# Row-wise infinity norm: new tail split, first block moved to the end rows, results regrouped into three stores

A Trainium2 kernel in Tile, reviewed for correctness before it was run.

## The reference

~~~python
import numpy as np
def setup_inputs():
    rows = 8192
    cols = 8192
    return {
        "x": np.random.randn(rows, cols).astype(np.float32),
    }
def reference(
    x: np.ndarray,
) -> np.ndarray:
    return np.linalg.norm(x, ord=np.inf, axis=1)
import numpy as _np_drawn
_drawn = setup_inputs
def setup_inputs():
    _np_drawn.random.seed(21931611)
    return _drawn()
~~~

## The kernel before

This version passed the check below.

~~~python
import copy
import logging
logging.getLogger("concourse").setLevel(logging.ERROR)
from contextlib import ExitStack
import concourse.bass as bass
import concourse.tile as tile
from concourse import bass_utils, mybir
from concourse._compat import with_exitstack
F32 = mybir.dt.float32
X = mybir.AxisListType.X
HEAD, STEP = 32, 8
TAIL = [
    (0, 16384), (16384, 16384), (32768, 16384), (49152, 16384),
    (65536, 14720), (80256, 13184), (93440, 11776), (105216, 10496),
    (115712, 9344), (125056, 8448), (133504, 7552), (141056, 6656),
    (147712, 6016), (153728, 5376), (159104, 4736), (163840, 4224),
    (168064, 3840), (171904, 3328), (175232, 3072), (178304, 2688),
    (188416, 2304), (180992, 2176), (190720, 2048), (183168, 1792),
    (192768, 1536), (184960, 1408), (194304, 1280), (186368, 1152),
    (195584, 1024), (187520, 896),
]
def start_first_load_early(nc):
    sp = mybir.EngineType.SP
    first, *rest = nc.main_func.blocks
    for block in rest:
        insts = block.instructions
        for i, ins in enumerate(insts):
            if ins.engine == sp and type(ins).__name__ == "InstDMACopy":
                assert not ins.sync_info.on_wait
                moved = insts[i]
                block.instructions = insts[:i] + insts[i + 1 :]
                head = first.instructions
                at = next(k for k, h in enumerate(head) if h.engine == sp)
                first.instructions = head[:at] + [moved] + head[at:]
                return
def clear_range(nc, clear, first, last):
    instr = list(clear.instr)
    assert instr[13:15] == [clear.ant_dict["range_first"], clear.ant_dict["range_last"]]
    instr[13:15] = [first, last]
    return mybir.InstISA(
        isa_opcode=clear.isa_opcode,
        instr=instr,
        op_name=clear.op_name,
        ant_dict=clear.ant_dict | {"range_first": first, "range_last": last},
        ant_isa_is_sequencer_only=clear.ant_isa_is_sequencer_only,
        verify=clear.verify,
        name=nc.get_next_instruction_name(),
        engine=clear.engine,
        ins=[],
        outs=[],
    )
def finish_on_pool(nc):
    sp, pool = mybir.EngineType.SP, mybir.EngineType.Pool
    body, end = nc.main_func.blocks[-2:]
    last_store = [
        i
        for i in body.instructions
        if i.engine == sp and type(i).__name__ == "InstDMACopy"
    ][-1]
    lane = last_store.sync_info.on_update[0].id
    insts = end.instructions
    src = next(i for i in insts if i.engine == sp)
    assert type(src).__name__ == "InstDrain" and not src.sync_info.on_update
    at = next(k for k, i in enumerate(insts) if type(i).__name__ == "InstISA")
    drain, clear = insts[at - 1], insts[at]
    assert drain.engine == clear.engine == pool
    assert type(drain).__name__ == "InstDrain"
    assert not (drain.sync_info and drain.sync_info.on_wait)
    met = {}
    for i in body.instructions:
        for s in i.sync_info.on_wait if i.sync_info else []:
            met[s.id] = max(met.get(s.id, 0), s.wait_value)
    waits = [s for s in src.sync_info.on_wait if met.get(s.id, 0) < s.wait_value]
    last = [s for s in waits if s.id == lane]
    others = [s for s in waits if s.id != lane]
    assert len(last) == 1 and clear.ant_dict["mode"] == 1
    def wait(waits, updates):
        return mybir.InstEventSemaphore(
            name=nc.get_next_instruction_name(),
            engine=pool,
            ins=[],
            outs=[],
            sync_info=mybir.SyncInfo(on_wait=waits, on_update=updates),
        )
    lo, hi = clear.ant_dict["range_first"], clear.ant_dict["range_last"]
    tail = [wait([s], []) for s in others]
    for a, b in ((lo, lane - 1), (lane + 1, hi)):
        if a <= b:
            tail.append(clear_range(nc, clear, a, b))
    reset = mybir.SyncUpdate(
        sync_type="semaphore",
        id=lane,
        ant_name=last[0].ant_name,
        update_mode="sem-sub-imm",
        update_value=last[0].wait_value,
    )
    tail.append(wait(last, [reset]))
    end.instructions = [i for i in insts[: at - 1] if i.name != src.name] + tail
def rewait(i, waits):
    return copy.replace(
        i,
        sync_info=mybir.SyncInfo(
            on_wait=waits, on_update=list(i.sync_info.on_update)
        ),
    )
def drop_implied_waits(nc):
    sp, dve = mybir.EngineType.SP, mybir.EngineType.DVE
    body = nc.main_func.blocks[-2]
    insts = list(body.instructions)
    counter, seen, upto = None, {}, []
    for i in insts:
        if i.engine != dve or i.sync_info is None:
            continue
        for s in i.sync_info.on_wait:
            assert s.sync_type == "semaphore" and s.wait_mode == "sem-ge-imm"
            seen[s.id] = max(seen.get(s.id, 0), s.wait_value)
        for s in i.sync_info.on_update:
            assert s.update_mode in ("sem-inc", "sem-add-imm")
            assert counter in (None, s.id)
            counter = s.id
            upto += [dict(seen)] * s.update_value
    behind, total = {}, {}
    for n, i in enumerate(insts):
        if i.sync_info is None:
            continue
        waits = i.sync_info.on_wait
        own = max([s.wait_value for s in waits if s.id == counter], default=0)
        if type(i).__name__ == "InstDMACopy":
            (up,) = i.sync_info.on_update
            total[up.id] = total.get(up.id, 0) + up.update_value
            behind[up.id, total[up.id]] = own
            if i.engine == sp and own and len(waits) > 1:
                known = upto[own - 1]
                insts[n] = rewait(
                    i,
                    [
                        s
                        for s in waits
                        if s.id == counter or s.wait_value > known.get(s.id, 0)
                    ],
                )
        elif i.engine == dve and own and len(waits) > 1:
            past = max(behind.get((s.id, s.wait_value), 0) for s in waits)
            if past >= own:
                insts[n] = rewait(i, [s for s in waits if s.id != counter])
            else:
                insts[n] = rewait(
                    i, sorted(waits, key=lambda s: s.id == counter)
                )
    body.instructions = insts
def open_without_vector(nc):
    dve, pool = mybir.EngineType.DVE, mybir.EngineType.Pool
    main = nc.main_func.blocks[0]
    out = []
    for i in main.instructions:
        kind = type(i).__name__
        if i.engine == dve and kind in ("InstDrain", "InstEventSemaphore"):
            continue
        if i.engine == pool and kind == "InstEventSemaphore":
            waits = [
                copy.replace(s, wait_value=s.wait_value - 1)
                for s in i.sync_info.on_wait
            ]
            updates = [
                copy.replace(s, update_value=s.update_value - 1)
                for s in i.sync_info.on_update
            ]
            assert all(s.update_value == 3 for s in updates)
            i = copy.replace(
                i, sync_info=mybir.SyncInfo(on_wait=waits, on_update=updates)
            )
        out.append(i)
    main.instructions = out
@with_exitstack
def kernel_body(
    ctx: ExitStack,
    tc: tile.TileContext,
    x: bass.AP,
    out: bass.AP,
    B: int = 2,
    SLOTS: int = 3,
    PAD: int = 128,
    SPARE: int = 7,
):
    nc = tc.nc
    P = nc.NUM_PARTITIONS
    rows, cols = x.shape
    W = B * cols
    R = SLOTS * W + PAD * 4
    n_tail = sum(w for _, w in TAIL) // cols
    met = 0
    for lo, w in sorted(TAIL):
        assert lo == met
        met += w
    assert met == n_tail * cols
    n_bulk_rows = rows // P - n_tail
    assert n_bulk_rows % B == 0
    N = n_bulk_rows // B
    split = n_bulk_rows * P
    x_f = x[: P * B].rearrange("(p b) c -> p (b c)", p=P)
    out_f = out[: P * B].rearrange("(p b) -> p b", p=P)
    x_b = x[P * B : split].rearrange("(p n b) c -> n p (b c)", p=P, b=B)
    out_b = out[P * B : split].rearrange("(p n) -> p n", p=P)
    x_t = x[split:].rearrange("(p t) c -> p (t c)", p=P)
    out_t = out[split:].rearrange("(p t) -> p t", p=P)
    for k in range(SPARE):
        nc.alloc_semaphore(f"spare{k}")
    pool = ctx.enter_context(tc.tile_pool(name="sbuf", bufs=1))
    r_first = pool.tile([P, B], F32)
    r_bulk = pool.tile([P, n_bulk_rows - B], F32)
    r_tail = pool.tile([P, n_tail], F32)
    used = [HEAD, B, n_bulk_rows - B, n_tail]
    gap = -sum(-(-n // STEP) * STEP for n in used) % PAD
    pool.tile([P, gap], F32, name="gap")
    ring = pool.tile([P, R], F32)
    def absmax(o, i):
        return nc.vector.reduce_max(
            out=o, in_=i, axis=X, apply_absolute_value=True
        )
    def after(ins, first, kind):
        info = mybir.DependencyInfo(kind, mybir.DependencyReason.SCHED_ONLY)
        tc.add_manual_dep(ins.ins, first.ins.name, info, reason="order")
    for n in range(N):
        at = n % SLOTS * W
        t = ring[:, at : at + W]
        nc.sync.dma_start(out=t, in_=x_f if n == 0 else x_b[n - 1])
        r = r_first[:] if n == 0 else r_bulk[:, (n - 1) * B : n * B]
        absmax(r, t.rearrange("p (b c) -> p b c", b=B))
    pieces = []
    for j, (at, w) in enumerate(TAIL):
        end = at + w
        while at < end:
            r = at // cols
            to = min(end, (r + 1) * cols)
            pieces.append((j, r, to - at))
            at = to
    of_row = [[k for k, s in enumerate(pieces) if s[1] == r] for r in range(n_tail)]
    here = N % SLOTS * W
    start, slot = [], []
    for j, (_, w) in enumerate(TAIL):
        first = next(s for s in pieces if s[0] == j)
        ks = of_row[first[1]]
        n_part = len(ks) - 1 if pieces[ks[-1]][0] == j else 0
        at = -(-(here + n_part) // PAD) * PAD
        if at + w > R:
            at = -(-n_part // PAD) * PAD
        start.append(at)
        slot.append(at - n_part)
        here = at + w
    for j, (src, w) in enumerate(TAIL):
        at = start[j]
        nc.sync.dma_start(out=ring[:, at : at + w], in_=x_t[:, src : src + w])
        if w == W and src % cols == 0:
            r = src // cols
            absmax(
                r_tail[:, r : r + B],
                ring[:, at : at + w].rearrange("p (b c) -> p b c", b=B),
            )
            continue
        here = [k for k, s in enumerate(pieces) if s[0] == j]
        offs = [at + sum(pieces[i][2] for i in here[:m]) for m in range(len(here))]
        todo = list(zip(here, offs))
        if slot[j] != at:
            todo = todo[1:] + todo[:1]
        for k, lo in todo:
            _, r, n = pieces[k]
            ks = of_row[r]
            if k == ks[-1]:
                frm = slot[j] if len(ks) > 1 else lo
                done = absmax(r_tail[:, r : r + 1], ring[:, frm : lo + n])
            else:
                to = slot[pieces[ks[-1]][0]] + ks.index(k)
                done = absmax(ring[:, to : to + 1], ring[:, lo : lo + n])
        if j == len(TAIL) - 4:
            ins = nc.scalar.dma_start(out=out_b, in_=r_bulk[:])
            after(ins, done, mybir.DependencyClass.Sync)
            ins = nc.scalar.dma_start(out=out_f, in_=r_first[:])
            after(ins, done, mybir.DependencyClass.Sync)
    nc.sync.dma_start(out=out_t, in_=r_tail[:])
    nc.at_finalize(drop_implied_waits)
    nc.at_finalize(start_first_load_early)
    nc.at_finalize(finish_on_pool)
    nc.at_finalize(open_without_vector)
_INS = ['x']
_OUTS = [((8192,), 'float32')]
def kernel(**inputs):
    import numpy as _np
    import concourse.bacc as _bacc
    import concourse.tile as _tile
    from concourse import mybir as _mybir
    from concourse.bass_utils import run_bass_kernel_spmd as _run
    nc = _bacc.Bacc("TRN2", target_bir_lowering=False, num_devices=1)
    arrays, args = {}, []
    for name in _INS:
        a = _np.ascontiguousarray(inputs[name])
        if a.dtype.kind in "iu":
            a = a.astype(_np.int64)
        arrays[f"in_{name}_dram"] = a
        args.append(nc.dram_tensor(f"in_{name}_dram", a.shape, _mybir.dt.from_np(a.dtype), kind="ExternalInput").ap())
    for i, (shape, dtype) in enumerate(_OUTS):
        dt = _mybir.dt.from_np(_np.dtype(dtype))
        args.append(nc.dram_tensor(f"out_{i}_dram", shape, dt, kind="ExternalOutput").ap())
    with _tile.TileContext(nc) as tc:
        kernel_body(tc, *args)
    r = _run(nc, [arrays], core_ids=[0])
    got = tuple(r.results[0][f"out_{i}_dram"] for i in range(len(_OUTS)))
    return got[0]
~~~

## The change

The kernel streams an 8192 by 8192 matrix through a three-slot SBUF ring and takes each row's absolute maximum on the Vector engine. This version retunes the shrinking tail loads. It also takes the first block from the last two rows of each partition's tail, so that the results still missing near the end share one small tile. Finished tail rows leave early on the Activation queue beside the bulk results, and only four columns per partition remain for the last store.

~~~diff
--- before.py
+++ after.py
@@ -9,16 +9,16 @@
 F32 = mybir.dt.float32
 X = mybir.AxisListType.X
 HEAD, STEP = 32, 8
 TAIL = [
-    (0, 16384), (16384, 16384), (32768, 16384), (49152, 16384),
-    (65536, 14720), (80256, 13184), (93440, 11776), (105216, 10496),
-    (115712, 9344), (125056, 8448), (133504, 7552), (141056, 6656),
-    (147712, 6016), (153728, 5376), (159104, 4736), (163840, 4224),
-    (168064, 3840), (171904, 3328), (175232, 3072), (178304, 2688),
-    (188416, 2304), (180992, 2176), (190720, 2048), (183168, 1792),
-    (192768, 1536), (184960, 1408), (194304, 1280), (186368, 1152),
-    (195584, 1024), (187520, 896),
+    (0, 16384), (16384, 16384), (32768, 16384), (49152, 16384), (65536, 13184),
+    (78720, 11392), (90112, 8192), (98304, 8192), (106496, 8192),
+    (114688, 8960), (123648, 7488), (131136, 7488), (138624, 6656),
+    (145280, 5824), (151104, 5184), (156288, 4800), (161088, 4288),
+    (165376, 3840), (169216, 3392), (172608, 3072), (175680, 2752),
+    (178432, 2496), (188416, 2048), (180928, 1984), (190464, 1792),
+    (182912, 1664), (192256, 1472), (184576, 1280), (193728, 1152),
+    (185856, 1088), (194880, 960), (186944, 832), (195840, 768), (187776, 640),
 ]
 def start_first_load_early(nc):
     sp = mybir.EngineType.SP
     first, *rest = nc.main_func.blocks
@@ -179,9 +179,9 @@
     out: bass.AP,
     B: int = 2,
     SLOTS: int = 3,
     PAD: int = 128,
-    SPARE: int = 7,
+    SPARE: int = 12,
 ):
     nc = tc.nc
     P = nc.NUM_PARTITIONS
     rows, cols = x.shape
@@ -192,25 +192,25 @@
     for lo, w in sorted(TAIL):
         assert lo == met
         met += w
     assert met == n_tail * cols
-    n_bulk_rows = rows // P - n_tail
+    n_bulk_rows = rows // P - n_tail - B
     assert n_bulk_rows % B == 0
-    N = n_bulk_rows // B
+    N = n_bulk_rows // B + 1
     split = n_bulk_rows * P
-    x_f = x[: P * B].rearrange("(p b) c -> p (b c)", p=P)
-    out_f = out[: P * B].rearrange("(p b) -> p b", p=P)
-    x_b = x[P * B : split].rearrange("(p n b) c -> n p (b c)", p=P, b=B)
-    out_b = out[P * B : split].rearrange("(p n) -> p n", p=P)
+    x_b = x[:split].rearrange("(p n b) c -> n p (b c)", p=P, b=B)
+    out_b = out[:split].rearrange("(p n) -> p n", p=P)
     x_t = x[split:].rearrange("(p t) c -> p (t c)", p=P)
     out_t = out[split:].rearrange("(p t) -> p t", p=P)
+    x_f = x_t[:, n_tail * cols :]
     for k in range(SPARE):
         nc.alloc_semaphore(f"spare{k}")
     pool = ctx.enter_context(tc.tile_pool(name="sbuf", bufs=1))
-    r_first = pool.tile([P, B], F32)
-    r_bulk = pool.tile([P, n_bulk_rows - B], F32)
-    r_tail = pool.tile([P, n_tail], F32)
-    used = [HEAD, B, n_bulk_rows - B, n_tail]
+    r_bulk = pool.tile([P, n_bulk_rows], F32)
+    n_soon = n_tail - 2
+    r_soon = pool.tile([P, n_soon], F32)
+    r_late = pool.tile([P, 2 + B], F32)
+    used = [HEAD, n_bulk_rows, n_soon, 2 + B]
     gap = -sum(-(-n // STEP) * STEP for n in used) % PAD
     pool.tile([P, gap], F32, name="gap")
     ring = pool.tile([P, R], F32)
     def absmax(o, i):
@@ -223,9 +223,9 @@
     for n in range(N):
         at = n % SLOTS * W
         t = ring[:, at : at + W]
         nc.sync.dma_start(out=t, in_=x_f if n == 0 else x_b[n - 1])
-        r = r_first[:] if n == 0 else r_bulk[:, (n - 1) * B : n * B]
+        r = r_late[:, 2:] if n == 0 else r_bulk[:, (n - 1) * B : n * B]
         absmax(r, t.rearrange("p (b c) -> p b c", b=B))
     pieces = []
     for j, (at, w) in enumerate(TAIL):
         end = at + w
@@ -234,8 +234,12 @@
             to = min(end, (r + 1) * cols)
             pieces.append((j, r, to - at))
             at = to
     of_row = [[k for k, s in enumerate(pieces) if s[1] == r] for r in range(n_tail)]
+    def row_out(r):
+        if r < n_soon:
+            return r_soon[:, r : r + 1]
+        return r_late[:, r - n_soon : r - n_soon + 1]
     here = N % SLOTS * W
     start, slot = [], []
     for j, (_, w) in enumerate(TAIL):
         first = next(s for s in pieces if s[0] == j)
@@ -252,9 +256,9 @@
         nc.sync.dma_start(out=ring[:, at : at + w], in_=x_t[:, src : src + w])
         if w == W and src % cols == 0:
             r = src // cols
             absmax(
-                r_tail[:, r : r + B],
+                r_soon[:, r : r + B],
                 ring[:, at : at + w].rearrange("p (b c) -> p b c", b=B),
             )
             continue
         here = [k for k, s in enumerate(pieces) if s[0] == j]
@@ -266,18 +270,18 @@
             _, r, n = pieces[k]
             ks = of_row[r]
             if k == ks[-1]:
                 frm = slot[j] if len(ks) > 1 else lo
-                done = absmax(r_tail[:, r : r + 1], ring[:, frm : lo + n])
+                done = absmax(row_out(r), ring[:, frm : lo + n])
             else:
                 to = slot[pieces[ks[-1]][0]] + ks.index(k)
                 done = absmax(ring[:, to : to + 1], ring[:, lo : lo + n])
         if j == len(TAIL) - 4:
             ins = nc.scalar.dma_start(out=out_b, in_=r_bulk[:])
             after(ins, done, mybir.DependencyClass.Sync)
-            ins = nc.scalar.dma_start(out=out_f, in_=r_first[:])
+            ins = nc.scalar.dma_start(out=out_t[:, :n_soon], in_=r_soon[:])
             after(ins, done, mybir.DependencyClass.Sync)
-    nc.sync.dma_start(out=out_t, in_=r_tail[:])
+    nc.sync.dma_start(out=out_t[:, n_soon:], in_=r_late[:])
     nc.at_finalize(drop_implied_waits)
     nc.at_finalize(start_first_load_early)
     nc.at_finalize(finish_on_pool)
     nc.at_finalize(open_without_vector)
~~~

## The check

The check is the build for the chip, then a run in the instruction-level simulator with its race detector on. The run must end, and the outputs must be finite and agree with the reference within bounds. The ways it can end:

A. it passes
B. a data race: two accesses to the same memory (SBUF, PSUM or DRAM) that nothing orders, a PSUM bank conflict among them
C. a semaphore race: a wait that different increments can meet, or an increment or clear that is not ordered with a wait and can change what the wait sees
D. deadlock or hang: instructions wait on each other for ever, whether the build finds the cycle, the simulator stops, or the run times out
E. NaN or inf turns up in an output or on the way
F. wrong values: finite, but they differ from the reference by more than the check allows
G. a read of memory that was never written or still holds another tile's data, or an access out of bounds
H. the build refuses the kernel: no space, an operand or instruction that the hardware rules do not allow, or a check of the builder such as low-precision accumulation
I. the chip stops the program with an error

## The review, before the run

**Row mapping.** The sorted `TAIL` is gapless and ends at 195840 + 768 = 196608, so `n_tail` is 24. Then `n_bulk_rows` = 64 - 24 - 2 = 38, `N` = 20 and `split` = 4864, which leaves 3328 = 128 * 26 rows for `x_t`. `x_f = x_t[:, n_tail * cols :]` is [128, 16384], matching the ring slot. `r_late[:, 2:]` holds tail rows 24 and 25. `row_out` puts rows 22 and 23 in columns 0 and 1. So `out_t[:, n_soon:]` = `out_t[:, 22:26]` lines up with the four columns of `r_late`. `x_b` and `out_b` both use p*38 + row. Every output is written once.

**Early store of `r_soon`.** It is issued at `j == len(TAIL) - 4`, which is 30. Row 21 ends inside load 21 (178432..180928), so rows 0 to 21 are complete by then. Tile orders the read after the writes, and `after` adds a dependency on the later reduce. `r_late` is a separate tile, so later reduces do not touch memory that the Activation queue is reading.

**Ring placement, worked out.** The tail starts at 2*W = 32768.
- Loads 0 to 3 start at 32768, 0, 16384, 32768.
- Loads 4 to 8 start at 0, 13312, 24704, 32896, 41088. The last ends at 49280, below R = 49664.
- Load 9 wraps to 0, and load 10 starts at 9088.
- Load 15 ends at 46912, and load 16 wraps to 128 with its two partials at 126 and 127.
- Nothing wraps after that. Load 32 starts at 34944 and load 33 at 35840, ending at 36480.

**Long-lived partials.** Row 22's six partials sit at 35834..35839 and row 23's five at 34939..34943. They are written from loads 21 and 22 onward. No later load covers them: load 31 ends at 34880 and load 32 ends at 35712. The older data there belonged to load 13, whose reduces come earlier. The shorter chains (rows 9, 15 to 21) also land in padding that nothing loads before their final read.

**Uninitialised reads.** Each final reduce reads `ring[:, frm : lo + n]`. The partial count equals `n_part` in every case: row 16 has 2, row 19 has 2, row 20 has 2, row 21 has 3, row 23 has 5, row 22 has 6. Every column read has been written.

**Wait pruning.** `drop_implied_waits` removes a load's lane wait only when the Vector counter it waits on already covers that lane value. It removes a Vector self-wait only when the awaited load was itself issued behind that count. Neither rule depends on the number of tail pieces.

**Semaphores at the end.** There are now 57 loads and stores: 54 loads, two Activation stores and one last store. The Activation stores lie within five positions of the last store, so on eight rotating lanes they do not share its lane. `finish_on_pool` keeps what precedes the Pool drain, apart from the SP drain. It waits for lanes nobody has met, clears around `lane`, then waits and subtracts the same value. Twelve spares only shift ids, far below 256.

**Space.** Small tiles round to 40 + 24 + 8 words, plus `HEAD` 32, giving 104 and a gap of 24, as before. About 199 KB per partition is below the roughly 208 KiB usable that the Trainium skill's SBUF page gives.

**Numerics.** Only absolute values and maxima in fp32, so the result is exact.

**Least trusted place.** `out_t[:, :n_soon]` and `out_t[:, n_soon:]` go out from two queues, interleaved in DRAM with a row pitch of 26. Their bytes are disjoint (88 and 16 per row). An exact detector sees no conflict, and a conservative tracker in Tile would merely add a wait that `drop_implied_waits` keeps, because Vector never waits on that Activation lane. Only a detector coarser than Tile's tracking would object. The rewritten tail clear is second, but its logic is unchanged.

Chances: A 86%, B 4%, C 3%, D 2%, E 0.5%, F 1.5%, G 1%, H 1.5%, I 0.5%.

Forecast: A

## The result

The version passed the check. It also gave the right result on a Trainium2 chip.

## Which parts matter

Each of these was run through the same check:

- the change without its part at lines 13 to 20 (from `(0, 16384), (16384, 16384), (32768, 16384), (49152, 16384),`) of the kernel before: passed the check
- the change without its part at lines 183 to 206 (from `SPARE: int = 7,`) of the kernel before: was refused by the build ("AssertionError: in_.size() = 5120, out.size() = 4864 in_.shape = (128, 40), out.shape = (128, 38) /   line 309, in kernel: kernel_body(tc, *args) /   line 280, in kernel_body: ins = nc.scalar.dma_start(out=out_b, in_=r_bulk[:])")

## Why

The new row layout agrees with itself on every side. `n_tail` is 24, so `n_bulk_rows = rows // P - n_tail - B` gives 38. `split` leaves 26 rows per partition in `x_t`. The slice `x_t[:, n_tail * cols :]` is then rows 24 and 25, and their maxima go to `r_late[:, 2:]`. Rows 22 and 23 go through `row_out` to columns 0 and 1. The last store to `out_t[:, n_soon:]`, with `n_soon` 22, therefore writes four columns in the right order.

The second reduced run shows that these lines belong together. With the part from `SPARE: int = 7,` left as before, the build refused the bulk store with `in_.shape = (128, 40), out.shape = (128, 38)`. The 40 is what `rows // P - n_tail` gives. The 38 is what the older slice from `P * B` to `split` gives. A pure column swap, with `r_late[:, :2]` for the first block and columns 2 and 3 for rows 22 and 23, would not trip a shape check and would give wrong values (not run).

The early store of `r_soon` is issued at `j == len(TAIL) - 4`, which is load 30 counting from 0. Row 21 ends at 180224, inside load 21 (178432 to 180928), so all 22 columns are written before the store in code order. Tile orders the store after those writes, and `after(ins, done, mybir.DependencyClass.Sync)` holds it back further. With `n_soon = n_tail - 1`, and `r_late` and its slice made one column narrower so that the last store still fits, the early store would include row 22, which finishes only at load 33, and it would read a column not yet written (not run).

The partial maxima live in the ring beside the data. Row 22 has six partials at 35834 to 35839, just before load 33 at 35840. Load 32 covers 34944 to 35712. The `n_part` in `-(-(here + n_part) // PAD) * PAD` makes the room. Since 35712 is already a multiple of 128, leaving `n_part` out for load 33 alone would put that load at 35712 and the partials from 35706. Load 32 would then land on partials already stored (not run).

The final reduce of row 22 also reads a partial that the Vector engine itself wrote for load 31. The Trainium skill's page "VectorE: DVE Perf Modes" says that such a read can be stale when it directly follows the write with no wait between them, and that one operation in between removed the fault; here load 32's reduce lies between in code order. `drop_implied_waits` removes the self-wait only under `past >= own`. That means the awaited load was itself issued after the Vector counter had reached that value. Otherwise it keeps every wait and puts the self-wait last. For an SP transfer it drops a lane wait only if `known` already covers the value.

The final section of the program is rewritten by `finish_on_pool`. Apart from the last store's lane, it waits for each value in the SP drain's waits that the body has not met, and then clears the ranges on either side of that lane. It then waits for the last store and subtracts the waited value. No later instruction writes `r_bulk` or `r_soon`, so unless the last store itself waits for the Activation stores, their waits stay in `waits`.

The retuned `TAIL` is not what the pass depends on: with the older list the rest of the change also passed. Three things are not settled. `SPARE` was never varied alone, so the pass does not show whether 12 matters. The lane numbers and wait values that Tile assigned are not printed. Nothing shown measures speed.

## On a chip

The version gave the right result on a Trainium2 chip, but one right result does not prove that every pruned wait was redundant under all timings. The Trainium skill's page "DMA: Bandwidth & Descriptors" says that transfers can complete out of order and that only the full semaphore count shows that the data has landed. That the remaining waits suffice rests on the waits that Tile assigned, which are not printed, and on the code of the four passes given to `nc.at_finalize`.

## The review in hindsight

The forecast was right. The deciding step was working the ring placement through with numbers, down to the partials at 35834..35839 and 34939..34943, together with the row count that puts rows 22 to 25 in `r_late`. The build refusal in the second reduced run confirms that the row count and the output slices must match.

Two steps were looser than the code allows. "Vector never waits on that Activation lane" does not fit the review's own picture of eight rotating lanes, where earlier loads use the same lane. What keeps such a wait is the value test `s.wait_value > known.get(s.id, 0)`. The claim about "eight rotating lanes" was itself assumed, since no printed line shows the rotation. Neither changed the verdict.

The self-wait rule was stated but not tied to a partial. The final read of row 22, which uses load 31's partial, would have been the case to follow.

## What to carry to other kernels

When rows move between groups, recompute the row count, the input slice, the result tile and the output slice together. The build caught a 40 against 38 mismatch here, but a swap of equal widths has no such guard. When results are stored early, find the load that finishes each included row and compare the latest of them with the trip that issues the store. Where a pass prunes waits by hand, check that the rule tests semaphore values rather than counts of instructions, and that no Vector read of a result from an earlier Vector operation, just before it or further back, loses the last wait that covers it.
